# A change to a kernel

A Trainium2 kernel in raw Bass. Each change is traced through the code before it is run; then its result is given, and at the end why.

## The inputs

From the reference program:

~~~python
D_MODEL = 1024
BATCH = 1
SEQ = 256
DEPTH = 4
GRID_W = 64
CTX_LEN = 256
N_MIXERS = 3
N_A = (DEPTH + 2) // 3
N_B = (DEPTH + 1) // 3
N_C = DEPTH // 3
DA_HEADS = 8
DA_HEAD_DIM = D_MODEL // (2 * DA_HEADS)
Q_BLOCK = 128
RET_HEADS = 4
RET_QK_DIM = D_MODEL // RET_HEADS
RET_V_DIM = 2 * RET_QK_DIM
RET_CHUNK = 128
NA_HEADS = 16
NA_HEAD_DIM = D_MODEL // NA_HEADS
NA_KH = 8
NA_KW = 16
FFN_HIDDEN = -(-8 * D_MODEL // (3 * 256)) * 256
ROPE_BASE = 10000.0
EPS = 1e-6
F32 = jnp.float32
kernel_name = 'hybrid_diffattn_retention_natten_prefix_trunk'
_drawn_inputs = setup_inputs
def setup_inputs(seed: int = 0) -> dict:
    key = jax.random.key(seed)
    ks = jax.random.split(key, 24)
    D = D_MODEL
    def nrm(k, shape, s):
        return jax.random.normal(k, shape, F32) * s
    gamma0 = 1.0 - 2.0 ** (-5.0 - jnp.arange(RET_HEADS, dtype=F32))
    decay_base = jnp.log(gamma0) - jnp.log1p(-gamma0)
    ret_in_w = 2 * RET_HEADS * RET_QK_DIM + 2 * RET_HEADS * RET_V_DIM
    return {
        'x': nrm(ks[0], (BATCH, SEQ, D), 1.0),
        'c': nrm(ks[1], (BATCH, D), 1.0),
        'ctx': nrm(ks[2], (BATCH, CTX_LEN, D), 1.0),
        'c_ctx': nrm(ks[3], (D,), 1.0),
        'w_ada': nrm(ks[4], (DEPTH, D, 6 * D), 0.5 * D ** -0.5),
        'b_ada': nrm(ks[5], (DEPTH, 6 * D), 0.02),
        'norm_g': 1.0 + nrm(ks[6], (DEPTH, 2, D), 0.02),
        'ffn_in': nrm(ks[7], (DEPTH, D, 2 * FFN_HIDDEN), D ** -0.5),
        'ffn_out': nrm(ks[8], (DEPTH, FFN_HIDDEN, D), FFN_HIDDEN ** -0.5),
        'final_g': 1.0 + nrm(ks[9], (D,), 0.02),
        'da_w_qkv': nrm(ks[10], (N_A, D, 3 * D), D ** -0.5),
        'da_w_o': nrm(ks[11], (N_A, D, D), D ** -0.5),
        'da_lambda': nrm(ks[12], (N_A, 4, DA_HEAD_DIM), 0.1),
        'da_subln': 1.0 + nrm(ks[13], (N_A, 2 * DA_HEAD_DIM), 0.02),
        'ret_w_in': nrm(ks[14], (N_B, D, ret_in_w), D ** -0.5),
        'ret_w_o': nrm(ks[15], (N_B, RET_HEADS * RET_V_DIM, D), (RET_HEADS * RET_V_DIM) ** -0.5),
        'ret_decay': decay_base[None, None, :] + nrm(ks[16], (N_B, 2, RET_HEADS), 0.1),
        'na_w_qkv': nrm(ks[17], (N_C, D, 3 * D), D ** -0.5),
        'na_w_o': nrm(ks[18], (N_C, D, D), D ** -0.5),
        'na_rpb': nrm(ks[19], (N_C, NA_HEADS, 2 * NA_KH - 1, 2 * NA_KW - 1), 0.02),
    }
def setup_inputs(seed=0):
    import zlib
    import numpy as np
    out = dict(_drawn_inputs(seed))
    spreads = {}
    factors = {'norm_g': 3.697, 'final_g': 7.923, 'da_lambda': 4.369, 'da_subln': 7.722, 'na_rpb': 64.0}
    for name, (base, spread) in spreads.items():
        noise = np.random.default_rng([zlib.crc32(name.encode()), seed]).standard_normal(out[name].shape)
        drawn = base * np.exp(spread * noise) if base else spread * noise
        out[name] = __import__('jax').numpy.asarray(drawn.astype(out[name].dtype))
    for name, factor in factors.items():
        out[name] = (out[name] * factor).astype(out[name].dtype)
    return out
~~~

## The kernel

This version passes the check below. Parts that the changes do not touch are left out, as marked.

~~~python
import math
from contextlib import ExitStack
import numpy as np
import concourse.bass as bass
from concourse import mybir
F32 = mybir.dt.float32
F32R = mybir.dt.float32r
F16 = mybir.dt.float16
ALU = mybir.AluOpType
ACT = mybir.ActivationFunctionType
AX = mybir.AxisListType
P = 128
D = 1024
KT = D // P
SEQ = 256
CTX = 256
TOK = SEQ + CTX
DEPTH = 4
GRID_W = 64
# ... lines 20 to 23 left out
DA_DIM = D // (2 * DA_HEADS)
# ... lines 25 to 28 left out
NA_HEADS = 16
NA_KH, NA_KW = 8, 16
NA_DIM = D // NA_HEADS
RPB_W = 2 * NA_KW - 1
RPB_PAD = 2 * GRID_W - 1
MOD = 6 * KT
EPS = 1e-6
RING = 4
# ... lines 37 to 40 left out
LOOPED = 4
ADA_TRIPS = ((10, 4), (1, 0))
# ... lines 43 to 51 stand in the diff
KINDS = [li % 3 for li in range(DEPTH)]
MIXER_UNITS = {0: 4 * KT, 1: RET_HEADS * 12 + 2 * KT, 2: 4 * KT}
FFN_UNITS = 3 * JT
UNITS = sum(MIXER_UNITS[k] + FFN_UNITS for k in KINDS)
def shape_tables():
# ... lines 57 to 62 left out
    half = DA_DIM // 2
# ... lines 64 to 91 left out
        self.links, self.trips, self.per = links, trips, per
# ... lines 93 to 103 left out
class Layer:
    def __init__(self, sem, li, first_unit):
        self.li, self.kind, self.par = li, KINDS[li], li % 2
        self.n, self.nf = first_unit, first_unit + MIXER_UNITS[self.kind]
        self.zq = li < DEPTH - 1
        self.W = TOK if self.zq else SEQ
        self.na = self.kind == 2
        self.da = sum(k == 0 for k in KINDS[:li])
        self.banks = 6 if self.zq else 4
# ... lines 113 to 118 left out
        self.s_done = sem(f"s_done_{li}")
# ... lines 120 to 122 left out
        self.y_ready = sem(f"y_ready_{li}")
# ... lines 124 to 134 left out
        else:
            self.qk_dve = sem(f"qk_dve_{li}")
            self.qk_act = sem(f"qk_act_{li}")
            self.negmax = sem(f"negmax_{li}")
# ... lines 139 to 147 left out
        self.u_lo_ready = sem(f"u_lo_ready_{li}")
        self.out_done = sem(f"out_done_{li}")
# ... lines 150 to 156 stand in the diff
        def sb(name, shape, dt=F32, at=ctx):
            return at.enter_context(nc.sbuf_tensor(name, shape, dt))
# ... lines 159 to 168 left out
        ones = sb("ones", [P, P])
# ... lines 170 to 177 left out
        w_raw = sb("w_raw", [P, RING, D])
        w_hi = sb("w_hi", [P, RING, D], F32R)
        w_lo = sb("w_lo", [P, RING, D], F32R)
        xT = sb("xT", [P, KT, TOK])
# ... lines 182 to 185 left out
        ssum, rstd = ssum_rstd[:, 0, :], ssum_rstd[:, 1, :]
        tmp = sb("tmp", [P, 2, TOK])
# ... lines 188 to 196 left out
            cond_l = sb("cond_l", [P, 2, D], F32, s)
# ... lines 198 to 203 left out
        with ExitStack() as s:
# ... lines 205 to 210 left out
            kT = sb("kT", [P, TOK], F32, s)
            with ExitStack() as s2:
                rot = sb("rot", [P, SEQ], F32, s2)
                e_x = sb("e_x", [P, 2, 2, TOK], F32, s2)
                e_z = sb("e_z", [P, 2, 2, CTX], F32, s2)
                a_x = sb("a_x", [P, 2, TOK], F32, s2)
# ... lines 217 to 224 stand in the diff
                n_z = sb("n_z", [P, 2, 2, CTX], F32, s2)
                nT = sb("nT", [P, 2, 3, TOK], F32, s2)
                n_st = sb("n_st", [P, 3, 8], F32, s2)
# ... lines 228 to 237 left out
        rpb_skew = nc.dram_tensor("rpb_skew", (NA_HEADS * 7, GRID_W, RPB_PAD), F32, kind="Internal").ap()
        low_banks = ctx.enter_context(nc.psum_tensor("low_banks", [P, 4, TOK], F32))
        high_banks = ctx.enter_context(nc.psum_tensor("high_banks", [P, 4, TOK], F32))
        bank = [low_banks[:, b, :] for b in range(4)] + [high_banks[:, b, :] for b in range(4)]
        cond_p = high_banks[:, :, :].rearrange("p (c a) n -> p c (a n)", c=2)
        raw_loaded = [sem(f"raw_loaded{r}") for r in range(RING)]
        small_in, x_loaded, table_in = sem("small_in"), sem("x_loaded"), sem("table_in")
        hi_ready, lo_ready, unit_used = sem("hi_ready"), sem("lo_ready"), sem("unit_used")
        ada_loaded = [sem(f"ada_loaded{r}") for r in range(ADA_RING)]
        first_loaded = [sem(f"first_loaded{g}") for g in range(ADA_FIRST // ADA_GROUP)]
        cond_loaded = sem("cond_loaded")
# ... lines 249 to 252 left out
        x_new, sq_ready = (sem("x_new"), sem("z_new")), (sem("x_sq_ready"), sem("z_sq_ready"))
        ssum_step = (sem("x_ssum_step"), sem("z_ssum_step"))
        ms_done, rstd_ready = (sem("x_ms_done"), sem("z_ms_done")), (sem("x_rstd_ready"), sem("z_rstd_ready"))
        norm_t, h_hi_ready = (sem("x_norm_t"), sem("z_norm_t")), (sem("x_h_hi_ready"), sem("z_h_hi_ready"))
        h_ready = (sem("x_h_ready"), sem("z_h_ready"))
        fin_ready, stored = sem("fin_ready"), sem("stored")
        skew_in, skew_out, rpb_zero = sem("skew_in"), sem("skew_out"), sem("rpb_zero")
# ... lines 260 to 262 left out
        for li in range(layers):
# ... lines 264 to 267 left out
        NORMS = 2 * layers
        apart = [0]
        for L in plan:
# ... lines 271 to 277 left out
        def _(sp):
# ... lines 279 to 305 left out
            def ada_load(la, r, i, per):
                sp.wait_ge(ada_done, i * per + (r + MOD * la - 1))
                sp.dma_start(ada_raw[:, r % 2, :], ada_w[bass.ds(i * per + (r + MOD * la), 1)]
                             .rearrange("a p n -> (a p) n")).then_inc(ada_loaded[r % 2], 16)
            sp.dma_start(cond_0[:, :, :], cond_in.partition_broadcast(P)).then_inc(cond_loaded, 16)
            for dst, src in ((bias_ada, ada_b), (gain, gains), (gain_f, final_g), (subln, subln_in),
                             (ident, ident_in)):
                sp.dma_start(dst[tuple([slice(None)] * len(dst.shape))], src).then_inc(small_in, 16)
            sp.dma_start(lam_sb[:, :, :, :], lam_in.partition_broadcast(P)).then_inc(small_in, 16)
            sp.dma_start(logit[:, :], decay_in.partition_broadcast(P)).then_inc(small_in, 16)
            ada_first_load(0)
            sp.dma_start(xT[:, :, :], xT_in).then_inc(x_loaded, 16)
            ada_first_load(1)
            ada_first_load(2)
            sp.wait_ge(ada_done, ADA_GROUP)
# ... lines 321 to 335 left out
            def bias_load(L, t, slot, reused):
                row = GRID_W * RPB_PAD
                if reused:
                    sp.wait_ge(L.negmax, t * L.banks - L.banks)
                for sub in range(2):
                    for qr in range(ROWS):
                        src = bass.AP(tensor=rpb_skew.tensor, offset=(ROWS - 1 - qr) * row + GRID_W - 1,
                                      ap=[[7 * row, NA_HEADS], [RPB_PAD - 1, GRID_W], [row, ROWS], [1, GRID_W]])
                        lo = GRID_W * (qr % 2)
                        dst = bias[lo:lo + GRID_W, slot, sub, qr // 2, :].rearrange("p (r k) -> p r k", k=GRID_W)
                        sp.dma_start(dst, src[bass.ds(t * 2 + sub, 1)].rearrange("a c r k -> (a c) r k"))\
                          .then_inc(bias_in[slot], 16)
            for L in plan:
                if L.na:
                    load_range(at, L.n + KT + RING)
                    at = L.n + KT + RING
                    sp.wait_ge(skew_out, 16)
                    for t in range(2):
                        bias_load(L, t, t, False)
                        loads(at)
                        loads(at + 1)
                        at += 2
                    with sp.Fori(0, (KT - 2) // 2) as i:
# ... lines 359 to 361 left out
                            loads(at + 2 * s + 1, i, 4)
                    at += 2 * (KT - 2)
                if L.li + 1 < layers:
                    load_range(at, L.nf + RING)
                    sp.wait_ge(rstd_ready[0], 2 * L.li + 2)
                    sp.dma_start(cond_l[:, :, :], cond_in.partition_broadcast(P)).then_inc(cond_loaded, 16)
                    at, r = L.nf + RING, 0
                    for trips, per in ADA_TRIPS:
                        with sp.Fori(0, trips) as i:
                            for j in range(RING):
                                loads(at + j, i, RING)
                                for k in range(j * per // RING, (j + 1) * per // RING):
                                    ada_load(L.li + 1, r + k, i, per)
                        at += trips * RING
                        r += trips * per
                    for k in range(ADA_LAST):
                        loads(at)
# ... lines 379 to 387 stand in the diff
            nc.gpsimd.memset(eps_c[:, :], EPS).then_inc(consts, 1)
# ... lines 389 to 396 stand in the diff
        def _(pe):
            def mm(dst, lhsT, rhs, start, stop, **kw):
                return nc.tensor.matmul(dst, lhsT, rhs, start=start, stop=stop, **kw)
            def three(dst, stat, mov, start, stop, **kw):
                mm(dst, stat[0], mov[0], start, False, **kw)
# ... lines 402 to 410 left out
            def unit(n, slot, dst, src, W, k0=0, start=True, stop=True, tiles=range(KT), at=0):
                if tiles[0] < KT // 2:
                    first(n)
                for k in tiles:
                    if k == max(KT // 2, tiles[0]):
                        take(n)
                    last = three(dst[:, at:W], weight(slot, k * P, k * P + P),
                                 (src[0][:, k0 + k, at:W], src[1][:, k0 + k, at:W]),
# ... lines 419 to 424 stand in the diff
                        pe.wait_ge(h_ready[c], q * KT + k + 1)
                    for g, b in enumerate(banks):
                        last = three(b[:, COLS[c]], weight(slot + g, k * P, k * P + P),
                                     (h_hi[:, k, COLS[c]], h_lo[:, k, COLS[c]]), k == 0, k == KT - 1)
# ... lines 429 to 448 left out
            def square_sum(q, c):
                pe.wait_ge(ssum_step[0], KT * (q + 1))
                if c and z_tiles(q + 1):
                    pe.wait_ge(ssum_step[1], z_tiles(q + 1))
                mm(bank[MS_BANKS[q % 2][c]][:, COLS[c]], ones[:, :], ssum[:, COLS[c]], True, True).then_inc(ms_done[c], 1)
# ... lines 454 to 485 left out
            def attention(L):
# ... lines 487 to 526 left out
                def mean_square(t, dst):
                    pe.wait_ge(L.osq_ready, t + 1)
                    mm(bank[dst][:, 0:L.W], ones[:, :], tmp[:, 1, 0:L.W], True, True).then_inc(L.oms_done, 1)
                def score(j):
# ... lines 531 to 538 left out
                    last.then_inc(L.s_done, 1)
# ... lines 540 to 542 left out
                def tile_na(t, slot, place):
                    if place >= 2:
                        pe.wait_ge(L.y_lo_ready, t - 1)
                    unit(t * 2 + n, slot, bank[6], H, L.W).then_inc(unit_used, 1)
                    if place == 0:
                        copied()
                    unit(t * 2 + (n + 1), slot + 1, bank[7], H, TOK).then_inc(unit_used, 1)
                    if place >= 1:
                        pe.wait_ge(L.qk_act, t + 1)
                        turn(t - 1)
                        weighted(t - 1, 6)
                    pe.wait_ge(L.qk_dve, t + 1)
                    pe.wait_ge(L.qk_act, t + 1)
# ... lines 556 to 576 stand in the diff
                        pe.wait_ge(L.qk_dve, t * 2 + 1)
                        if place < 3:
                            unit(t * 2 + (n + 2), slot + 2, bank[6], H, L.W, tiles=range(Q_AHEAD))
                        else:
                            pe.wait_ge(L.y_lo_ready, OUT_AHEAD)
                            unit(L.n + 3 * KT, L.n + 3 * KT, bank[out_bank(L, 0)], (y_hi, y_lo), L.W, stop=False,
# ... lines 583 to 589 stand in the diff
                if L.na:
                    tile_na(0, n, 0)
# ... lines 592 to 595 left out
                else:
                    o_bank, ms_bank = da_banks(L)
# ... lines 598 to 605 left out
            def project(L, q, last_turn, last_weighted, last_mean_square):
                e0 = KT * q
                if L.kind != 1:
                    n = L.n + 3 * KT
                    def part(s, tiles):
# ... lines 611 to 628 left out
                    for s in range(3):
                        part(s, (KT - 1,)).then_inc(unit_used, 1)
                    part(3, range(KT // 2, KT)).then_inc(unit_used, 1)
                    for s in range(4, L.first):
                        part(s, range(KT)).then_inc(unit_used, 1)
                    for s in range(L.first, KT):
                        unit(n + s, n + s, bank[out_bank(L, s)], (y_hi, y_lo), SEQ).then_inc(L.half_done, 1)
                    for s in range(L.first, KT):
                        pe.wait_ge(x_new[0], e0 + s + 1)
                        if s == L.first:
                            unit(n + s, n + s, bank[out_bank(L, s)], (y_hi, y_lo), TOK, at=SEQ, tiles=range(KT // 2))
                            square_sum(q, 0)
                        tiles = range(KT // 2 if s == L.first else 0, KT)
# ... lines 642 to 648 stand in the diff
                    R = (ry_hi, ry_lo)
                    with pe.Fori(0, 3) as i:
                        for s in range(2):
                            pe.wait_ge(x_new[0], i * 2 + (e0 + s - 1))
                            u = 2 * s
                            unit(i * 4 + (n + u), n + u, bank[s], R, L.W, stop=False).then_inc(unit_used, 1)
# ... lines 655 to 659 left out
                    for s in range(2):
                        unit(n + 2 * s, n + 2 * s, bank[4 + s], R, SEQ, stop=False)
                        unit(n + 2 * s + 1, n + 2 * s + 1, bank[4 + s], R, SEQ, KT, start=False).then_inc(L.half_done, 1)
                    for s in range(2):
                        pe.wait_ge(x_new[0], e0 + 7 + s)
# ... lines 665 to 667 left out
                        unit(n + 2 * s, n + 2 * s, bank[4 + s], R, TOK, stop=False, at=SEQ,
                             tiles=range(0 if s else KT // 2, KT)).then_inc(unit_used, 1)
                        unit(n + 2 * s + 1, n + 2 * s + 1, bank[4 + s], R, TOK, KT, start=False, at=SEQ)                            .then_inc(unit_used, 1)
            def retention(L, q):
                def head(h, opens):
                    def head_unit(u, b, **kw):
                        unit(h * 12 + (L.n + u), L.n + u, bank[b], H, TOK, **kw).then_inc(unit_used, 1)
                    pe.wait_ge(L.ors_ready, h + 1)
                    pe.wait_ge(L.y_ready, h * ET + 2)
                    if opens:
                        opening(L.n, q, True)
                    else:
                        head_unit(0, 0)
                        head_unit(1, 1)
                        for u in range(2, 4):
                            pe.wait_ge(L.y_ready, h * ET + (u + 1))
# ... lines 684 to 717 left out
                    mm(bank[1][:, :], ones[:, :], ssum[:, :], True, True).then_inc(L.oms_done, 1)
                    unit(h * 12 + (L.n + 10), L.n + 10, bank[2], H, TOK, tiles=range(3, KT)).then_inc(unit_used, 1)
# ... lines 720 to 724 left out
            def ffn(L, q):
                n, li = L.nf, L.li
                ada = li + 1 < layers
                def pair(at, slot, banks):
                    for g in range(2):
                        unit(at + g, slot + g, banks[g], H, L.W).then_inc(unit_used, 1)
# ... lines 731 to 741 left out
                for half in range(2):
                    banks = bank[4 * half:4 * half + 4]
                    if half and ada:
                        pe.wait_ge(ada_done, MOD * (li + 2))
                    def step(n_at, slot, k_at, begin, signal):
# ... lines 747 to 752 left out
                        for j, (kk, m) in enumerate(pairs):
# ... lines 754 to 757 left out
                            if m == 0:
                                pe.wait_ge(L.u_lo_ready, JT if half else k_at + (kk + 1))
                                mov[kk] = (moving(u_hi, k_at + kk, 0, L.W), moving(u_lo, k_at + kk, 0, L.W))
                            last = three(banks[m][:, 0:L.W], weight(slot, kk * 512 + m * P, kk * 512 + m * P + P),
                                         mov[kk], begin and kk == 0, True, skip_group_check=True)
# ... lines 763 to 769 stand in the diff
                        def part(s, m, c):
                            for kk in range(2):
                                k, col = 2 * s + kk, kk * 512 + m * P
                                last = three(banks[m][:, COLS[c]], weight(n + s, col, col + P),
                                             (u_hi[:, k, COLS[c]], u_lo[:, k, COLS[c]]), False, True,
                                             skip_group_check=True)
                            return last
                        for m in range(4):
# ... lines 778 to 783 stand in the diff
                                    pe.wait_ge(x_new[0], KT * (q + 1) + 5 + m)
                                last = part(s, m, 1)
                                if m == 3:
                                    last.then_inc(unit_used, 1)
                                elif s == body + lead - 1:
                                    last.then_inc(L.out_done, 1)
# ... lines 790 to 801 left out
            for L in plan:
                if L.kind == 1:
                    retention(L, 2 * L.li)
                    last = (None,) * 3
                else:
                    values(L, 2 * L.li)
# ... lines 808 to 814 stand in the diff
            def log_exp_tables():
                nc.scalar.preload_act_table_set("natural_log_exp_and_others")
            def conv(c, i=0, stride=0):
                if c >= UN:
                    return
                r = c % RING
# ... lines 821 to 827 stand in the diff
                for j in range(lead):
                    conv(c + j)
                if count >= RING:
                    with act.Fori(0, count // RING) as i:
                        for j in range(RING):
                            conv(c + lead + j, i, RING)
            def square(e, m, W, slot):
                act.wait_ge(x_new[0], e)
                src = xT[:, m, 0:W] if isinstance(m, int) else xT[:, bass.ds(m, 1), 0:W].rearrange("p a n -> p (a n)")
                nc.scalar.activation(tmp[:, slot, 0:W], src, ACT.Square).then_inc(sq_ready[0], 1)
            def stream_square(q, m, c):
                act.wait_ge(x_new[c], z_tiles(q + 1) - (KT - 1 - m) if c else KT * q + m + 1)
                nc.scalar.activation(tmp[:, m % 2, COLS[c]], xT[:, m, COLS[c]], ACT.Square).then_inc(sq_ready[c], 1)
# ... lines 841 to 843 left out
            def root(q, c):
                act.wait_ge(ms_done[c], q + 1)
# ... lines 846 to 909 left out
            def values(L):
                for i in range(2):
                    for s in range(3):
                        conv(L.n + AHEAD + 4 * i + s)
                    for tb in (0, 2):
                        act.wait_ge(L.v_done, i * 3 + (tb + 1))
                        nc.scalar.activation(v_all[:, tb, i * 512:i * 512 + 512], bank[V_BANKS[i][tb]][:, :], ACT.Copy)\
                            .then_inc(L.v_act, 1)
# ... lines 918 to 928 stand in the diff
                            last = nc.scalar.activation(dst, bank[j][:, :], ACT.Exp, bias=st[:, 0, col:col + 1],
                                                        accum_out=st[:, 1, col:col + 1])
                        else:
                            for qb in range(2):
                                dst = (n_z if L.na else e_z)[:, sub, qb, :]
                                col = 4 * sub + 2 + qb
                                last = nc.scalar.activation(dst, bank[j][:, qb * CTX:qb * CTX + CTX], ACT.Exp,
                                                            bias=st[:, 0, col:col + 1],
                                                            accum_out=st[:, 1, col:col + 1])
                        last.then_inc(L.e_ready, 1)
# ... lines 939 to 942 left out
                def turned(t):
                    per = L.groups // (2 if L.na else 1)
                    order = [g for g in range(1, per)] + [0]
                    for p in range(L.groups):
# ... lines 947 to 949 left out
                        nc.scalar.activation(dst, bank[g][:, :], ACT.Copy).then_inc(L.aT_ready, 1)
# ... lines 951 to 953 left out
                def high(t, o_bank, ms_bank, between=None):
# ... lines 955 to 957 left out
                    if L.na:
                        nc.scalar.activation(y, o, ACT.Copy).then_inc(L.y_hi_ready, 1)
                    else:
                        nc.scalar.activation(tmp[:, 1, 0:L.W], o, ACT.Square).then_inc(L.osq_ready, 1)
# ... lines 962 to 965 left out
                        act.wait_ge(L.y_ready, t + 1)
                        nc.scalar.activation(y, tmp[:, 0, 0:L.W], ACT.Copy).then_inc(L.y_hi_ready, 1)
                def tile_na(t, c, i, place):
# ... lines 969 to 972 left out
                    nc.scalar.activation(qT[:, :], bank[6][:, :], ACT.Copy, scale=NA_DIM ** -0.5)\
                        .then_inc(L.qk_act, 1)
# ... lines 975 to 980 left out
                def tile_da(t, c, i, place):
# ... lines 982 to 984 left out
                    elif L.li == 0:
                        act.wait_ge(mod_ready, 2)
                    if L.zq:
# ... lines 988 to 997 stand in the diff
                if L.na:
# ... lines 999 to 1003 left out
                    exps(KT - 1, range(L.banks))
                    value_rows(KT - 1)
                    turned(KT - 1)
# ... lines 1007 to 1013 stand in the diff
                exps(KT - 1, range(1, L.banks))
                value_rows(KT - 1)
                turned(KT - 1)
                high(KT - 1, LAST_O, LAST_MS)
# ... lines 1018 to 1030 left out
            def retention(L):
                with own.loop(RET_HEADS, 1) as h:
# ... lines 1033 to 1046 left out
                    for tb in (0, 2):
                        act.wait_ge(L.v_done, h * 3 + (tb + 1))
                        nc.scalar.activation(rv[:, tb, :], bank[4 + tb][:, :], ACT.Copy).then_inc(L.v_act, 1)
                    hconv(7, 8, 9)
                    for e in range(ET):
# ... lines 1052 to 1054 left out
                        nc.scalar.activation(tmp[:, e % 2, :], bank[4 + e][:, :], ACT.Square).then_inc(L.osq_ready, 1)
# ... lines 1056 to 1077 left out
            def ffn(L, e0):
# ... lines 1079 to 1083 left out
                with act.Fori(0, JT // 2) as i:
                    for s in range(2):
# ... lines 1086 to 1090 left out
                        nc.scalar.activation(u_hi[:, bass.ds(i * 2 + s, 1), 0:L.W].rearrange("p a n -> p (a n)"),
                                             tmp[:, s, 0:L.W], ACT.Copy).then_inc(L.u_hi_ready, 1)
# ... lines 1093 to 1112 left out
            for m in range(KT):
                if m >= 2:
                    act.wait_ge(ssum_step[0], m - 1)
# ... lines 1116 to 1120 left out
            for L in plan:
# ... lines 1122 to 1131 left out
                elif L.kind == 1:
                    act.dma_start(ret_rope[:, :, :], ret_rope_in).then_inc(table_in, 16)
                    act.dma_start(ret_exp[:, :, :, :], ret_exp_in).then_inc(table_in, 16)
# ... lines 1135 to 1146 stand in the diff
                project(L, q)
                if not L.zq:
# ... lines 1149 to 1158 left out
        def _(dve):
# ... lines 1160 to 1207 left out
            def residual(L, which, src, m, W):
                for c in range(W // SEQ):
                    last = stream_residual(L, which, src, m, c)
                last.then_inc(x_new[0], 1)
# ... lines 1212 to 1215 left out
            def add_square(e, slot, W, first=False):
                dve.wait_ge(sq_ready[0], e)
                if not first:
                    dve.wait_ge(ssum_step[0], e - 1)
                V.tensor_tensor(out=ssum[:, 0:W], in0=ssum[:, 0:W], in1=tmp[:, slot, 0:W], op=ALU.add)\
                    .then_inc(ssum_step[0], 1)
            def add_stream_square(q, m, c):
                e = z_tiles(q + 1) - (KT - 1 - m) if c else KT * q + m + 1
                dve.wait_ge(sq_ready[c], e)
                if e > 1:
                    dve.wait_ge(ssum_step[c], e - 1)
                V.tensor_tensor(out=ssum[:, COLS[c]], in0=ssum[:, COLS[c]], in1=tmp[:, m % 2, COLS[c]], op=ALU.add)\
                    .then_inc(ssum_step[c], 1)
# ... lines 1229 to 1237 left out
            def low_part(q, L, m, c):
                dve.wait_ge(h_hi_ready[c], q * KT + m + 1)
                at = 3 * KT * (q % 2) + m
                V.scalar_tensor_tensor(out=h_lo[:, m, COLS[c]], in0=tmp[:, m % 2, COLS[c]],
                                       scalar=mod[:, L.par, at, c:c + 1], in1=h_hi[:, m, COLS[c]].bitcast(F32),
# ... lines 1243 to 1250 stand in the diff
                    low_part(q, L, m - 1, c)
                low_part(q, L, KT - 1, c)
            def after_feed_forward(q, P_, L, n):
                def x_residual(m):
                    dve.wait_ge(P_.out_done, 6 + m - 3)
                    stream_residual(P_, 5, bank[m], m, 0).then_inc(x_new[0], 1)
                def z_residual(m):
                    if m < KT - 1:
                        dve.wait_ge(P_.out_done, 10 + m - 3)
# ... lines 1260 to 1368 left out
                own(V.tensor_tensor(out=src, in0=src, in1=da_rope[:, table, :], op=ALU.mult))
                return V.tensor_tensor(out=dst, in0=src, in1=rot[:, :], op=ALU.add)
# ... lines 1371 to 1380 stand in the diff
                                                    in1=bias[:, slot, sub, j // 2, :], op=ALU.add))
                            col = 4 * sub + j // 2
                            last = V.tensor_reduce(out=st[:, 0, col:col + 1], in_=bank[j][:, :], axis=AX.X, op=ALU.max,
                                                   negate=True)
                        else:
                            last = V.tensor_reduce(out=st[:, 0, 4 * sub + 2:4 * sub + 4],
                                                   in_=bank[j][:, :].rearrange("p (q k) -> p q k", q=2), axis=AX.X,
                                                   op=ALU.max, negate=True)
                        last.then_inc(L.negmax, 1)
                def weights_(t):
                    dve.wait_ge(L.e_ready, t * L.banks + L.banks)
# ... lines 1392 to 1413 left out
                def subnorm(t, o_bank):
                    dve.wait_ge(L.ors_ready, t + 1)
                    V.scalar_tensor_tensor(out=tmp[:, 0, 0:L.W], in0=bank[o_bank][:, 0:L.W],
                                           scalar=subln[:, L.da:L.da + 1], in1=rstd[:, 0:L.W], op0=ALU.mult,
                                           op1=ALU.mult).then_inc(L.y_ready, 1)
# ... lines 1419 to 1422 left out
                def masked(t, slot):
                    dve.wait_ge(bias_in[slot], t * 64 + (128 - 64 * slot))
# ... lines 1425 to 1430 left out
                def tile_na(t, place, slot):
# ... lines 1432 to 1434 left out
                    V.tensor_copy(kT[:, :], bank[7][:, :]).then_inc(L.qk_dve, 1)
                    if place:
                        low(t - 1, 6)
                def tile_da(t, place):
# ... lines 1439 to 1441 left out
                    if L.zq:
                        dve.wait_ge(L.qk_act, t * 2 + 1)
                    rotate(bank[6][:, 0:SEQ], qT[:, 0:SEQ], 0).then_inc(L.qk_dve, 1)
                    dve.wait_ge(L.qk_act, t * (1 + L.zq) + (1 + L.zq))
                    dve.wait_ge(L.qk_dve, t * 2 + 1)
                    rotate(bank[7][:, 0:SEQ], kT[:, 0:SEQ], 2).then_inc(L.qk_dve, 1)
# ... lines 1448 to 1453 left out
                if L.na:
# ... lines 1455 to 1457 left out
                        for s in range(2):
                            tile_na(i * 2 + (2 + s), 1, s)
# ... lines 1460 to 1465 stand in the diff
                    for s in range(2):
                        tile_da(i * 2 + (2 + s), 1)
                weights_(KT - 1)
                subnorm(KT - 1, LAST_O)
                low(KT - 1, LAST_O)
            def project(L, q):
                e0 = KT * q
                if L.kind != 1:
                    n = L.n + 3 * KT
# ... lines 1475 to 1481 stand in the diff
                    for s in range(2):
                        dve.wait_ge(unit_used, i * 4 + (n + 2 * s + 2))
                        residual(L, 2, bank[s], i * 2 + s, L.W)
                        add_square(i * 2 + (e0 + s + 1), s % 2, L.W)
            def retention(L):
                with own.loop(RET_HEADS, 5 + ET) as h:
# ... lines 1488 to 1494 left out
                    half = [tmp[:, j // 2, SEQ * (j % 2):SEQ * (j % 2) + SEQ] for j in range(4)]
# ... lines 1496 to 1512 left out
                    for g in range(3):
                        dve.wait_ge(L.s_done, h * 3 + (g + 1))
# ... lines 1515 to 1547 left out
            def ffn(L, e0):
# ... lines 1549 to 1573 left out
                if ada:
# ... lines 1575 to 1582 left out
                    own(V.memset(ssum[:, :], 0.0))
                    modulation(li + 1)
                else:
                    with dve.Fori(0, JT // 2) as i:
# ... lines 1587 to 1603 stand in the diff
                    dve.sem_inc(L.y_ready, ET)
                    dve.sem_inc(L.ors_ready, 1)
            own(V.memset(ssum[:, :], 0.0))
# ... lines 1607 to 1632 left out
            for L in plan:
# ... lines 1634 to 1647 left out
                dve.sem_inc(L.u_free, 2)
# ... lines 1649 to 1669 left out
def _stream(inputs, layers):
    units = []
    seen = {0: 0, 1: 0, 2: 0}
    for li in range(layers):
        kind = KINDS[li]
# ... lines 1675 to 1696 left out
def kernel(layers=DEPTH, **inputs):
# ... lines 1698 to 1718 left out
    W = SEQ if layers == DEPTH else TOK
# ... lines 1720 to 1724 left out
~~~

## The check

Each version is built for the chip and then run in the instruction-level simulator with its race detector on. The run must end, and the outputs must be finite and agree with the reference within bounds. A version can fail by a data race, a semaphore race, a deadlock, NaN or inf, wrong values, a read of memory that it has not written, or a refusal by the build. The simulator fills memory that was never written with NaN and refuses most reads of bytes that still belong to an earlier tile.

## Change 1, to the kernel above

~~~diff
--- before.py
+++ after.py
@@ -43,9 +43,9 @@
 ADA_LAST = 8
 OUT_REST = (3, 0, 1, 2, 4, 5)
 OUT_AHEAD = 4
+HALVES = (slice(0, D // 2), slice(D // 2, D))
 V_BANKS = ((0, 1, 2, 3), (6, 7, 4, 5))
 LAST_O, LAST_MS = 4, 5
-K_FRONT = 6
 Q_AHEAD = 3
 COLS = (slice(0, SEQ), slice(SEQ, TOK))
 MS_BANKS = ((3, 4), (7, 6))
@@ -150,7 +150,9 @@
 def out_bank(L, m):
     return ((7, 6) if L.zq else (6, 7))[m] if m < 2 else OUT_REST[m - 2]
 def da_banks(L):
-    return (6, 7) if L.zq else (LAST_O, LAST_MS)
+    return (3, 7) if L.zq else (LAST_O, LAST_MS)
+def score_order(L):
+    return (0, 1, 2, 4, 5, 3) if L.zq and not L.na else tuple(range(L.banks))
 def trunk(nc, xT_in, cond_in, weights, ada_w, ada_b, gains, final_g, lam_in, subln_in, decay_in,
           rpb_in, da_rope_in, ret_rope_in, ret_exp_in, na_mask_in, ident_in, out, layers=DEPTH):
     with ExitStack() as ctx:
@@ -217,8 +219,9 @@
                 a_z = sb("a_z", [P, 2, CTX], F32, s2)
                 aT = sb("aT", [P, 3, TOK], F32, s2)
                 d_st = sb("d_st", [P, 4, 8], F32, s2)
+                rpb_rows = sb("rpb_rows", [NA_HEADS * 7, RPB_PAD], F32, s2)
             with ExitStack() as s2:
-                rpb_rows = sb("rpb_rows", [NA_HEADS * 7, RPB_PAD], F32, s2)
+                sb("before_mask", [P, P], F32, s2)
                 na_mask = sb("na_mask", [P, GRID_W], F32, s2)
                 bias = sb("bias", [P, 2, 2, 2, SEQ], F32, s2)
                 n_x = sb("n_x", [P, 2, 2, TOK], F32, s2)
@@ -379,9 +382,10 @@
                         ada_load(L.li + 1, r + k, 0, 0)
                         at += 1
             load_range(at, UN)
-            sp.wait_ge(fin_ready, KT)
-            sp.dma_start(out, xT[:, :, 0:SEQ if layers == DEPTH else TOK]).then_inc(stored, 16)
-            sp.wait_ge(stored, 16)
+            for m in range(0, KT, 2):
+                sp.wait_ge(fin_ready, m + 2)
+                sp.dma_start(out[:, m:m + 2, :], xT[:, m:m + 2, 0:SEQ if layers == DEPTH else TOK]).then_inc(stored, 16)
+            sp.wait_ge(stored, 16 * KT // 2)
         @block.gpsimd
         def _(pool):
             nc.gpsimd.memset(ones[:, :], 1.0).then_inc(consts, 1)
@@ -389,8 +393,8 @@
             nc.gpsimd.memset(one_c[:, :], 1.0).then_inc(consts, 1)
             with pool.Fori(0, UN // RING) as i:
                 for r in range(RING):
-                    pool.wait_ge(hi_ready, i * RING + r + 1)
-                    for part in (slice(0, D // 2), slice(D // 2, D)):
+                    for j, part in enumerate(HALVES):
+                        pool.wait_ge(hi_ready, i * (2 * RING) + (2 * r + j + 1))
                         nc.gpsimd.tensor_tensor(out=w_lo[:, r, part], in0=w_raw[:, r, part], in1=w_hi[:, r, part],
                                                 op=ALU.subtract).then_inc(lo_ready, 1)
         @block.tensor
@@ -419,6 +423,13 @@
                                  start and k == 0, stop and k == KT - 1)
                 return last
             H = (h_hi, h_lo)
+            def last_square_sum(q):
+                pe.wait_ge(ssum_step[0], KT * (q + 1) - 1)
+                b = bank[MS_BANKS[q % 2][0]][:, COLS[0]]
+                mm(b, ones[:, :], ssum[:, COLS[0]], True, False)
+                pe.wait_ge(sq_ready[0], KT * (q + 1))
+                mm(b, ones[:, :], tmp[:, 1, COLS[0]], False, True).then_inc(ms_done[0], 1)
+                pe.sem_inc(ssum_step[0], 1)
             def rows(slot, banks, c, tiles, q=None):
                 for k in tiles:
                     if q is not None:
@@ -556,21 +567,14 @@
                     for j in range(L.banks):
                         score(j)
                 def tile_da(t, slot, place):
-                    if L.zq and place >= 2:
-                        pe.wait_ge(L.y_ready, t - 1)
                     ahead = 0 if L.zq or place == 0 else Q_AHEAD
                     unit(t * 2 + n, slot, bank[6], H, L.W, tiles=range(ahead, KT)).then_inc(unit_used, 1)
                     if place == 0:
                         copied()
-                    unit(t * 2 + (n + 1), slot + 1, bank[7], H, TOK, tiles=range(K_FRONT))
+                    unit(t * 2 + (n + 1), slot + 1, bank[7], H, TOK).then_inc(unit_used, 1)
                     if place >= 1:
                         turn(t - 1)
-                    unit(t * 2 + (n + 1), slot + 1, bank[7], H, TOK, tiles=range(K_FRONT, KT)).then_inc(unit_used, 1)
-                    if place >= 1:
-                        if L.zq:
-                            pe.wait_ge(L.qk_dve, t * 2 + 1)
-                            pe.wait_ge(L.qk_act, t * 2 + 1)
-                        elif place >= 2:
+                        if not L.zq and place >= 2:
                             pe.wait_ge(L.y_ready, t - 1)
                         weighted(t - 1, o_bank)
                     if not L.zq:
@@ -583,7 +587,9 @@
                                  tiles=range(OUT_AHEAD))
                     pe.wait_ge(L.qk_dve, t * 2 + 2)
                     pe.wait_ge(L.qk_act, (t + 1) * (1 + L.zq))
-                    for j in range(L.banks):
+                    for j in score_order(L):
+                        if j == o_bank and place >= 1:
+                            pe.wait_ge(L.y_ready, t)
                         score(j)
                         if j == 1 and place >= 1:
                             mean_square(t - 1, ms_bank)
@@ -642,7 +648,7 @@
                         unit(n + s, n + s, bank[out_bank(L, s)], (y_hi, y_lo), TOK, at=SEQ, tiles=tiles)\
                             .then_inc(unit_used, 1)
                     if not L.zq:
-                        square_sum(q, 0)
+                        last_square_sum(q)
                 else:
                     pe.wait_ge(L.y_ready, RET_HEADS * ET + 2)
                     n = L.n + 12 * RET_HEADS
@@ -763,7 +769,7 @@
                             if signal and kk == 1 and m < 3:
                                 last.then_inc(L.out_done, 1)
                         last.then_inc(unit_used, 1)
-                    if half and L.zq:
+                    if half:
                         for s in range(body):
                             step(n + s, n + s, 2 * s, s == 0, False)
                         take(n + body + lead - 1)
@@ -778,6 +784,8 @@
                             for s in range(body, body + lead):
                                 last = part(s, m, 0)
                             last.then_inc(L.out_done, 1)
+                        if not L.zq:
+                            continue
                         for s in range(body, body + lead):
                             for m in range(4):
                                 if s == body:
@@ -808,7 +816,7 @@
                     last = attention(L)
                 project(L, 2 * L.li + 1, *last)
                 ffn(L, 2 * L.li + 1)
-            square_sum(NORMS, 0)
+            last_square_sum(NORMS)
         @block.scalar
         def _(act):
             own = Links(act, act_own)
@@ -821,7 +829,8 @@
                 act.wait_ge(raw_loaded[r], i * (16 * stride // RING) + 16 * (c // RING + 1))
                 if c >= RING:
                     act.wait_ge(unit_used, i * stride + (c - RING + 1))
-                nc.scalar.activation(w_hi[:, r, :], w_raw[:, r, :], ACT.Copy).then_inc(hi_ready, 1)
+                for part in HALVES:
+                    nc.scalar.activation(w_hi[:, r, part], w_raw[:, r, part], ACT.Copy).then_inc(hi_ready, 1)
             def convs(c, count):
                 count = min(count, UN - c)
                 lead = count % RING
@@ -918,11 +927,12 @@
                     conv(L.n + AHEAD + 4 * i + 3)
             def attention(L):
                 n = L.n + KT
-                def exps(t, banks):
-                    for j in banks:
+                def exps(t, places):
+                    for p in places:
+                        j = score_order(L)[p]
                         sub = j % 2
                         st = n_st if L.na else d_st
-                        act.wait_ge(L.negmax, t * L.banks + (j + 1))
+                        act.wait_ge(L.negmax, t * L.banks + (p + 1))
                         if j < 4:
                             dst = (n_x if L.na else e_x)[:, j // 2, sub, :]
                             col = 4 * sub + j // 2
@@ -988,10 +998,10 @@
                         act.wait_ge(unit_used, t * 2 + (n + 1))
                         nc.scalar.activation(qT[:, SEQ:TOK], bank[6][:, SEQ:TOK], ACT.Copy, scale=DA_DIM ** -0.5)\
                             .then_inc(L.qk_act, 1)
+                    act.wait_ge(unit_used, t * 2 + (n + 2))
+                    nc.scalar.activation(kT[:, SEQ:TOK], bank[7][:, SEQ:TOK], ACT.Copy).then_inc(L.qk_act, 1)
                     if place:
                         turned(t - 1)
-                    act.wait_ge(unit_used, t * 2 + (n + 2))
-                    nc.scalar.activation(kT[:, SEQ:TOK], bank[7][:, SEQ:TOK], ACT.Copy).then_inc(L.qk_act, 1)
                     ahead(c, i)
                     if place:
                         high(t - 1, *da_banks(L), lambda: exps(t, (0,)))
@@ -1007,7 +1017,15 @@
                     high(KT - 1, LAST_O, LAST_MS)
                     return
                 tile_da(0, n, 0, 0)
+                if L.li == 0:
+                    act.wait_ge(rpb_zero, 1)
+                    pad = GRID_W - NA_KW
+                    act.dma_start(rpb_rows[:, pad:pad + RPB_W], rpb_in).then_inc(skew_in, 16)
                 tile_da(1, n + 2, 0, 1)
+                if L.li == 0:
+                    act.wait_ge(skew_in, 16)
+                    act.dma_start(rpb_skew, rpb_rows[:, :].unsqueeze(1).to_broadcast([7 * NA_HEADS, GRID_W, RPB_PAD]))\
+                       .then_inc(skew_out, 16)
                 with own.loop((KT - 2) // 2, 2) as i:
                     for s in range(2):
                         tile_da(i * 2 + (2 + s), n + 4 + 2 * s, i, 2)
@@ -1135,12 +1153,6 @@
                     retention(L)
                 else:
                     act.dma_start(na_mask[:, :], na_mask_in).then_inc(table_in, 16)
-                    act.wait_ge(rpb_zero, 1)
-                    pad = GRID_W - NA_KW
-                    act.dma_start(rpb_rows[:, pad:pad + RPB_W], rpb_in).then_inc(skew_in, 16)
-                    act.wait_ge(skew_in, 16)
-                    act.dma_start(rpb_skew, rpb_rows[:, :].unsqueeze(1).to_broadcast([7 * NA_HEADS, GRID_W, RPB_PAD]))\
-                       .then_inc(skew_out, 16)
                     values(L)
                     attention(L)
                 q = 2 * L.li + 1
@@ -1243,8 +1255,6 @@
                                        op0=ALU.add, op1=ALU.subtract).then_inc(h_ready[c], 1)
             def stream_norm(q, L, c):
                 rooted(q, c)
-                if L.kind == 2 and q == 2 * L.li and c:
-                    V.memset(rpb_rows[:, :], 0.0).then_inc(rpb_zero, 1)
                 scaled(q, L, 0, c)
                 for m in range(1, KT):
                     scaled(q, L, m, c)
@@ -1371,10 +1381,11 @@
             def attention(L, e0):
                 n = L.n + KT
                 st = n_st if L.na else d_st
-                def maxima(t, slot, banks):
-                    for j in banks:
+                def maxima(t, slot, places):
+                    for p in places:
+                        j = score_order(L)[p]
                         sub = j % 2
-                        dve.wait_ge(L.s_done, t * L.banks + (j + 1))
+                        dve.wait_ge(L.s_done, t * L.banks + (p + 1))
                         if j < 4:
                             if L.na:
                                 own(V.tensor_tensor(out=bank[j][:, 0:SEQ], in0=bank[j][:, 0:SEQ],
@@ -1460,6 +1471,8 @@
                     masked(KT - 1, 1)
                     low(KT - 1, LAST_O)
                     return
+                if L.li == 0:
+                    V.memset(rpb_rows[:, :], 0.0).then_inc(rpb_zero, 1)
                 tile_da(0, 0)
                 tile_da(1, 1)
                 with own.loop((KT - 2) // 2, 2 * (3 + 4)) as i:
@@ -1475,7 +1488,8 @@
                     for m in range(L.first):
                         dve.wait_ge(unit_used, n + m + 1)
                         residual(L, 2, bank[out_bank(L, m)], m, L.W)
-                        add_square(e0 + m + 1, m % 2, L.W)
+                        if m < KT - 1:
+                            add_square(e0 + m + 1, m % 2, L.W)
                     return
                 n = L.n + 12 * RET_HEADS
                 with dve.Fori(0, 3) as i:
@@ -1587,17 +1601,19 @@
                         hidden(i, 0, 0, 0)
                 n += 2 * JT
                 for half in range(1 if L.zq else 2):
-                    banks = bank[4 * half:4 * half + 4]
                     n += JT // 2
                     for m in range(4):
-                        if m < 3:
-                            dve.wait_ge(L.out_done, 6 * half + 3 + m + 1)
+                        if half:
+                            dve.wait_ge(L.out_done, 6 + m + 1)
+                        elif m < 3:
+                            dve.wait_ge(L.out_done, 3 + m + 1)
                         else:
                             dve.wait_ge(unit_used, n)
-                        residual(L, 5, banks[m], 4 * half + m, L.W)
+                        residual(L, 5, bank[4 * half + m], 4 * half + m, L.W)
                         if m:
                             add_square(e0 + 4 * half + m, (m - 1) % 2, L.W)
-                    add_square(e0 + 4 * half + 4, 1, L.W)
+                    if half == 0:
+                        add_square(e0 + 4, 1, L.W)
             dve.sem_inc(x_new[0], KT)
             for L in plan:
                 if L.kind == 1:
~~~

### Trace

1. Hunks in order.
 - Constants: adds `HALVES`, drops `K_FRONT`.
 - `da_banks` gives (3, 7) for a `zq` layer; new `score_order` gives (0,1,2,4,5,3).
 - SBUF: `rpb_rows` moves to the end of the differential-attention scope; `before_mask` fills its old place.
 - SP: the output goes out in four DMAs on `stored`.
 - Pool and ACT: `hi_ready` counts twice per unit.
 - PE: `last_square_sum`; whole K unit before `turn`; score order with a `y_ready` wait; second FFN half split by `part` in the last layer too.
 - ACT: `exps` by place; K copy before `turned`; skew DMAs moved from layer 2 to layer 0.
 - DVE: `maxima` by place; `rpb_rows` memset in layer 0; last `add_square` dropped in two places; `out_done` waits.

2. Output DMAs. m = 0, 2, 4, 6 wait `fin_ready` for 2, 4, 6, 8. Four DMAs add 64 and the wait is `16 * KT // 2` = 64, the full total, so no partial count matters. Closed.

3. Half conversions. ACT raises `hi_ready` to 2c+1 and 2c+2 for unit c. Pool, trip i, ring r, half j waits 8i+2r+j+1: 1, 2, 3, ... 8, then 9. Each half of `w_lo` reads the matching half of `w_hi`. `unit` calls `first(n)` before tiles 0..3 (columns 0..511) and `take(n)` at tile 4, matching two `lo_ready` counts per unit. The bodies of `first` and `take` are left out.

4. Differential scores, zq layer, tile t. Does bank 3 serve both O(t-1) and score 3 of tile t? `weighted(t - 1, o_bank)` writes it after score 3 of t-1 was exponentiated, since `weights_` waits `e_ready` for all banks of t-1 and `turn` uses the result. The new score goes last, after `pe.wait_ge(L.y_ready, t)`. At t=1 that is 1, raised by `subnorm(0, 3)`; at t=7 it is 7. The `turned` groups fill `aT` with 3 groups, banks 0..2, so bank 3 is free of them. Closed by that wait.

5. Bank 7 holds K of tile t, then the mean square of t-1. The second write comes after `qk_dve` 2t+2 and `qk_act` 2(t+1), which close both K reads. K of t+1 comes after score 3 of t, which waited for `y_ready` t, hence for the root that read bank 7. Closed.

6. Deadlock? ACT in `high(t-1)` runs `exps(t, (0,))`, needing `negmax` 6t+1, needing score place 0. PE issues scores 0 and 1, then `mean_square`, without `y_ready`. ACT then roots, DVE subnorms, PE scores bank 3 at place 5. DVE's printed helpers allow it; the order inside its `tile_da` is left out. Places and `s_done` agree: p=3 is bank 4, p=5 is bank 3, both engines using `score_order(L)[p]`. Layer 2 gets the plain range.

7. K copy first. ACT waits `unit_used` 2t+n+2 before writing `kT`; scores of t-1 precede that unit on PE, and the Trainium skill's tensor engine page says matmuls complete in program order. Closed.

8. `last_square_sum(7)`. DVE adds m=0..6, `ssum_step` 63 = 8*8-1. PE adds `ones × ssum`, then after `sq_ready` 64 `ones × tmp[:, 1]`; square 7 is in slot 1. The bank is 7, whose output m=1 is already taken. `pe.sem_inc` gives 64. Can PE's sequencer increment let DVE write `ssum` before the matmul finishes? Later normalising goes through `ms_done`, which is attached to the matmul. The next DVE add waits `ssum_step` 64, so the mixed incrementers stay in sequence. For q=8: 71, `sq_ready` 72, bank 3. Closed.

9. Last layer FFN half 1. `part(s, m, 0)` raises `out_done` to 7, 8, 9, 10; DVE waits 6+m+1, the same. `continue` skips `unit_used` for the lead units, but these are the last units of the stream, and `conv` only waits for c-RING+1 with c below UN. At most RING units can be held, so none is missed.

10. `rpb_rows`, first write. DVE memset raises `rpb_zero`, ACT waits 1, loads, waits `skew_in` 16, then issues the replicated read of `rpb_rows` to DRAM. This is ordered. `rpb_skew` readers wait `sp.wait_ge(skew_out, 16)`. That closes the DRAM side.

11. Who may overwrite the bytes of `rpb_rows` after the DMA starts? Offsets in the inner scope: rot 1024, e_x 8192, e_z 4096, a_x 4096, a_z 2048, aT 6144, d_st 128, so `rpb_rows` is at 25728..26236. In the neighbourhood scope `nT` begins at 512+256+8192+8192+4096 = 21248 and ends at 33536, so it covers it. That writer follows `bias_in`, which follows `skew_out`. Closed for `nT`.

12. What of layer 0's FFN and layer 1? The scopes share space. `u_hi` and `u_lo` are indexed over JT = 22 tiles of TOK: 2 * 22 * 2048 = 90112 bytes. Before `rpb_rows` in the outer attention scope there are about `y_hi`, `y_lo` (32 KiB), `v_all` (16 KiB), `qT`, `kT` (4 KiB) and perhaps tables, putting it near 77 to 83 KiB of its scope. Can all live apart? Weights 48, xT 16, h_hi and h_lo 32, tmp 4 make 100 KiB; adding u 88 and attention above 80 exceeds the roughly 208 KiB usable. With both scopes starting at one base, 88 KiB of u plus `cond_l` covers that offset. The allocation lines are left out, so the overlap is strongly implied rather than printed.

13. Is the DMA's read ordered before those FFN writes? It increments only `skew_out`. The printed waiter is SP's, inside `if L.na` at layer 2. No omitted wait can sit in layer 0 or 1: the passing code issued this DMA in layer 2 after `table_in`'s load, so such a wait would have hung it. ACT carries on after issuing; issue is not completion, and the Trainium skill's DMA page gives only the completion semaphore as ordering. Formerly SP's `skew_out` wait fed the bias loads and so preceded layer 2's FFN. The move to layer 0 lost that link: writes to u in layer 0, or retention's tiles in layer 1, follow the read by time alone.

14. Weighing. Counts, banks and reordered scores close. The fault met first is the unfenced read of `rpb_rows` against the next owner of its bytes, a write after read with no semaphore path. The values would likely be right, since the DMA finishes long before, so a detector report is the expected form. The doubt is the unseen placement.

Verdict before the run: it fails with a data race (chance of passing: 36 in 100).

### Result

The version failed with a data race.

~~~text
RaceCondition: Single-core race (core 0)
WRITE(cond_l) without proper synchronization with prior op READ(rpb_rows) that updates skew_out to 16, but this WRITE only waited on skew_out >= 0. Both are SDMA packets (numbered per (queue, engine) ring, over the whole run, in the order their producers registered them): prior is packets on HWDGE queue of Activation (qActDynamicHW) engines 0,1,2,3,4,5,6,7,8,9,10,11,12,13,14,15 (#2 on engine 0); current is packets on HWDGE queue of SP (qSPDynamicHW) engines 0,1,2,3,4,5,6,7,8,9,10,11,12,13,14,15 (#57 on engine 0): different DMA queues, and nothing but a waited semaphore orders packets across qu [cut]
Prior Instruction I-9777 : ACT DMACopy wait:S[skew_in]>=16 out=[dt.float32@rpb_skew_set:[[127, 7168], [1, 1], [1, 127]]] in=[dt.float32@rpb_rows_set:[[127, 112], [0, 64], [1, 127]]] queue=qActDynamicHW mode=Copy oob_is_err=True cce_op=AluOpType.bypass single_packet=False ant_dge_precooked=False  update:S[skew_out]+=16
Current Instruction I-152 :  SP DMACopy wait:S[x_rstd_ready]>=2 out=[dt.float32@cond_l_set:[[2048, 128], [1, 2048]]] in=[dt.float32@in_cond_set:[[0, 128], [1, 2048]]] queue=qSPDynamicHW mode=Copy oob_is_err=True cce_op=AluOpType.bypass single_packet=False ant_dge_precooked=True  update:S[cond_loaded]+=16
~~~

## Trying a fix

Step 13 found this: I-9777 is the replicated ACT read of `rpb_rows`, and I-152 the SP load of `cond_l`, gated only by `x_rstd_ready` 2. Waiting for `skew_out` 16 on ACT before its last layer-0 exponentials orders that load and all later owners downstream of ACT.

~~~diff
--- before.py
+++ after.py
@@ -1030,4 +1030,6 @@
                     for s in range(2):
                         tile_da(i * 2 + (2 + s), n + 4 + 2 * s, i, 2)
+                if L.li == 0:
+                    act.wait_ge(skew_out, 16)
                 exps(KT - 1, range(1, L.banks))
                 value_rows(KT - 1)
~~~

The wait counts the DMA's full 16 and stands before ACT's root for the second norm, which SP's `rstd_ready` wait of 2 likely follows, and before the FFN and retention writes. The DMA was issued earlier on ACT and needs nothing later, so no deadlock arises. The risk is in code not reached yet: the mixed `ssum_step` increments, the last FFN half and the neighbourhood layer. The steps that closed those counts make a pass more likely than not. Chance of passing: 77 in 100.

The patched version passed the check.

The run confirms that the ACT wait orders the read before the `cond_l` load, and the check, without a chip run, reached no further fault. The patch cures the race and keeps the change. It gives up the overlap of the skew copy with ACT's last layer-0 exponentials. `sp.wait_ge(skew_out, 16)` directly before the `cond_l` load would order the reported pair too. That every later owner follows ACT rests on left-out lines and was not tested alone.

## Why change 1 failed

Only a waited completion semaphore orders two DMAs on different queues, as the Trainium skill's DMA page has it. Before change 1 the copy was issued in layer 2, where SP waited for `skew_out` ahead of the bias loads and so ahead of any later write from SP. On a chip the ordering is missing in the same way; whether the read would still be in flight there was not run.

The trace in hindsight. The forecast was right. Step 13 decided it: `skew_out` has no printed waiter before layer 2, and issue is not completion. Steps 12 and 13 reached the overlap by scope sums and named u and retention's tiles as writers; step 12 also named `cond_l`, the writer reported. The result settles the placement doubt for `cond_l`; whether u or retention's tiles cover those bytes too is not shown. Step 12 rested on left-out allocation lines, step 3 on the bodies of `first` and `take`, step 4 on the value of `L.groups`, step 6 on the order inside DVE's `tile_da`, and step 9 on the size of `lead`. The patched version's pass shows no fault in those places. The sums of step 11 hold when recounted.

To carry over. When a DMA that reads an SBUF buffer is moved to an earlier layer, or its buffer to another scope, check that every later owner of those bytes comes after a wait on that DMA's completion semaphore, not merely after a signal from the engine that issued it.
